# Two-layer decoder with stick-breaking and three-branch sparse attention

A Trainium2 kernel in Tile, and a series of changes to it. Each change is traced through the code, then its result is given.

Each layer projects its input with matmuls on a high and a low part of every operand, and runs a stick-breaking phase X and then a sparse-attention phase Y. TensorE keeps program order; the other engines are scheduled by Tile. A `Pacer` adds up the estimated time of the matmuls: `pump` and `until` issue the `X_FILL` or `Y_FILL` generators between attention steps, and `later` queues dependent work by due time. PSUM has two `acc` banks, four `S` banks, one `o` bank and one `tp` bank, and pools with a fixed slot count per tag hold weights and intermediates. Slots are released after the last access to a tile, which orders reuse.

## The inputs

The reference program's inputs, by name, type and shape:

~~~text
x: float32 [1, 512, 1024]
positions: int32 [1, 512]
norm_g: float32 [2, 1024]
w_in: float32 [2, 1024, 5912]
q_norm_g: float32 [2, 64]
k_norm_g: float32 [2, 3, 64]
cmp_pe: float32 [2, 2, 32, 64]
cmp_w1: float32 [2, 2, 2048, 256]
cmp_b1: float32 [2, 2, 256]
cmp_w2: float32 [2, 2, 256, 64]
w_up_a: float32 [2, 512, 1024]
w_up_b: float32 [2, 512, 1024]
w_out: float32 [2, 1024, 1024]
~~~

## The kernel

This version passes the check below. Parts that the changes do not touch are left out, as marked.

~~~python
import heapq
import math
from collections import deque
from contextlib import ExitStack
import numpy as np
import concourse.bass as bass
import concourse.tile as tile
from concourse import mybir
from concourse._compat import with_exitstack
from concourse.masks import make_identity
F32 = mybir.dt.float32
F32R = mybir.dt.float32r
BF16 = mybir.dt.bfloat16
I32 = mybir.dt.int32
AF = mybir.ActivationFunctionType
ALU = mybir.AluOpType
AX = mybir.AxisListType
PSUM = bass.MemoryType.PSUM
P = 128
S = 512
D = 1024
KD = D // P
NT = S // P
DEPTH = 2
NIN = 5912
HD = 64
C_SQ, C_SK, C_SV, C_SZ, C_NQ = 0, 512, 1024, 1536, 2048
C_KC, C_VC, C_KS, C_VS, C_KW, C_VW = 2560, 2688, 2816, 2944, 3072, 3200
C_NG, C_NZ, C_GA, C_GB = 3328, 3352, 3864, 4888
NCMP = 31
EPS = 1e-6
NEG = -1e30
VN = 280
PRIO = 300
FIRST_R = 6
N_WARM = (3, 2, 2, 3)
LAT = {'norm': 5.0, 'mlp_t': 11.0, 'mlp_w2': 5.0, 'mlp_k': 20.0, 'sb0': 3.0, 'sb': 4.5, 'ang': 1.5, 'sin': 0.5}
PRIO_SB = 600
PRIO_EV = 900
X_GAP = (3.5, 3.4)
Y_GAP = 1.5
Y_LAT = (8.5, 8.0, 8.0, 10.0)
N_GATE = 13
@with_exitstack
def kernel_body(
    ctx: ExitStack,
    tc: tile.TileContext,
    x: bass.AP,
    positions: bass.AP,
    norm_g: bass.AP,
    w_in: bass.AP,
    q_norm_g: bass.AP,
    k_norm_g: bass.AP,
    cmp_pe: bass.AP,
# ... lines 55 to 63 left out
):
    nc = tc.nc
    V, A, T, G = nc.vector, nc.scalar, nc.tensor, nc.gpsimd
    ctx.enter_context(tc.manual_schedule(engines={mybir.EngineType.PE}))
    cp = ctx.enter_context(tc.tile_pool(name="cp", bufs=1))
    hp = ctx.enter_context(tc.tile_pool(name="hp", bufs=KD))
    wraw = ctx.enter_context(tc.tile_pool(name="wraw", bufs=4))
    wsp = ctx.enter_context(tc.tile_pool(name="wsp", bufs=3))
    zp = ctx.enter_context(tc.tile_pool(name="zp", bufs=1))
    gp = ctx.enter_context(tc.tile_pool(name="gp", bufs=1))
    wk = ctx.enter_context(tc.tile_pool(name="wk", bufs=6))
    ps = ctx.enter_context(tc.tile_pool(name="ps", bufs=1, space=PSUM))
    dram = ctx.enter_context(tc.tile_pool(name="dr", bufs=1, space=bass.MemoryType.DRAM))
    def bank(tag, bufs):
        return ps.tile([P, 512], F32, tag=tag, name=tag, bufs=bufs)
    def acc_bank():
        return bank("acc", 2)
    def s_bank():
        return bank("S", 4)
    def o_bank():
        return bank("o", 1)
    def t_bank():
        return bank("tp", 1)
    gin = cp.tile([16, P], F32, name="gin")
    nc.scalar.dma_start(gin, norm_g.rearrange("l (k p) -> (l k) p", p=P))
    cst = cp.tile([P, 34], F32, name="cst")
    nc.scalar.dma_start(cst, consts_in)
    mpos_i = cp.tile([HD, 32], I32, name="mpos_i")
    V.memset(mpos_i, 0)
    for g in range(2):
        nc.gpsimd.dma_start(mpos_i[g * 32:g * 32 + NCMP],
                            bass.AP(tensor=positions.tensor, offset=positions.offset, ap=[[16, NCMP], [1, 32]]))
    identf = cp.tile([P, P], F32, name="identf")
    make_identity(nc, identf)
    identb = cp.tile([P, P], BF16, name="identb")
    V.tensor_copy(identb, identf)
    onesf = cp.tile([P, P], F32, name="onesf")
    V.memset(onesf, 1.0)
    eps_t = cp.tile([P, 1], F32, name="eps_t")
    V.memset(eps_t, EPS)
    halfpi = cp.tile([P, 1], F32, name="halfpi")
    V.memset(halfpi, math.pi / 2)
    xs = [dram.tile([KD, P, S], F32, name=f"xs{l}") for l in range(depth)]
    r_bc = cp.tile([P, S], F32, name="r_bc")
    r_col = cp.tile([P, NT], F32, name="r_col")
    cols = cp.tile([P, 32], F32, name="cols")
    with tc.high_priority(offset=3000):
        pt = t_bank()
        T.transpose(pt[:, 0:16], gin, identf[0:16, 0:16])
        V.tensor_copy(cols[:, 0:16], pt[:, 0:16])
    class H:
        pass
    def order(ins, before):
        tc.add_manual_dep(ins.ins, before.ins.name,
                          mybir.DependencyInfo(mybir.DependencyClass.NoSync, mybir.DependencyReason.DATA),
                          reason="table order")
    def load_table(name, after=()):
        ld = tc.keep_in_program_order(A.preload_act_table_set(name))
        for i in after:
            order(ld, i)
        return ld
    def load_exp_ln(after=()):
        return load_table("natural_log_exp_and_others", after)
    lns, exps, sigs = deque(maxlen=10), deque(maxlen=10), deque(maxlen=2)
    def act_ln(dst, src, **kw):
        lns.append(act_exp(dst, src, AF.Ln, **kw))
    def sigmoid_exp_ln(dst, src):
        A.activation(dst, src, AF.Abs)
        A.activation(dst, dst, AF.Exp, scale=-1.0)
        act_ln(dst, dst, bias=1.0)
        V.scalar_tensor_tensor(dst, src, 0.0, dst, op0=ALU.min, op1=ALU.subtract)
        A.activation(dst, dst, AF.Exp)
    def copy_pool(dst, src):
        G.tensor_scalar(dst, src, 1.0, 0.0, op0=ALU.mult, op1=ALU.add)
    blk = cp.tile([P, P], F32, name="blk")
# ... lines 139 to 141 left out
    nones = cp.tile([P, P], F32R, name="nones")
    V.tensor_scalar(nones, onesf, -1.0, None, op0=ALU.mult)
    scr = wk.tile([P, P], F32, tag="wk", name="scr")
    G.affine_select(scr, onesf, pattern=[[-1, P]], compare_op=ALU.is_ge, fill=0.0, base=0, channel_multiplier=1)
    ntri = cp.tile([P, P], F32R, name="ntri")
    V.tensor_scalar(ntri, scr, -1.0, None, op0=ALU.mult)
    zero = wk.tile([P, P], F32, tag="wk", name="zero")
    V.memset(zero, 0.0)
    mk_sb = cp.tile([P, P], F32, name="mk_sb")
    V.memset(mk_sb, -NEG)
    G.affine_select(mk_sb, mk_sb, pattern=[[1, P]], compare_op=ALU.is_gt, fill=NEG, base=0, channel_multiplier=-1)
    mk_n = cp.tile([P, 2, P], BF16, name="mk_n")
    mtmp2 = wk.tile([P, P], F32, tag="wk", name="mtmp2")
# ... lines 155 to 157 left out
    mk_c = cp.tile([P, NT, 32], F32, name="mk_c")
# ... lines 159 to 163 left out
    valid = cp.tile([P, NT], F32, name="valid")
    V.memset(valid, 1.0)
    G.affine_select(valid, valid, pattern=[[P, NT]], compare_op=ALU.is_ge, fill=0.0, base=-31, channel_multiplier=1)
    C1 = 6.28125
    rem = 2 * math.pi - C1
    C2 = float(np.float32(np.round(rem * 2.0 ** 21) / 2.0 ** 21))
    C3 = float(np.float32(rem - C2))
    MAGIC = 12582912.0
    def reduce_angle(ang, kt):
        V.tensor_scalar(kt, ang, 1.0 / (2 * math.pi), MAGIC, op0=ALU.mult, op1=ALU.add)
        V.tensor_scalar(kt, kt, MAGIC, None, op0=ALU.subtract)
        for c in (C1, C2, C3):
            V.scalar_tensor_tensor(ang, kt, -c, ang, op0=ALU.mult, op1=ALU.add)
        V.tensor_scalar(ang, ang, -3.1415925, 3.1415925, op0=ALU.max, op1=ALU.min)
    cos_t = cp.tile([P, S], F32, name="cos_t")
    sin_t = cp.tile([P, S], F32, name="sin_t")
    cos_m = cp.tile([HD, 32], F32, name="cos_m")
    sin_m = cp.tile([HD, 32], F32, name="sin_m")
    pe_t = cp.tile([P, DEPTH, 2, 32], F32, name="pe_t")
    vcz = cp.tile([P, 2, P], F32, name="vcz")
# ... lines 184 to 187 left out
    def act_exp(dst, src, func, **kw):
        ins = A.activation(dst, src, func, **kw)
        if sin_tab.n > 0:
            sin_tab.n -= 1
            order(ins, sin_tab.load)
        return ins
    def angles_load():
        pos_i = wk.tile([P, S], I32, tag="wk", name="pos_i")
        nc.sync.dma_start(pos_i, positions[0:1, :].to_broadcast([P, S]))
        pc.later(LAT["ang"], lambda: angles_reduce(pos_i))
    def angles_reduce(pos_i):
        V.tensor_copy(sin_t, pos_i)
# ... lines 200 to 202 left out
        mp1 = cp.tile([HD, 1], F32, name="mp1")
# ... lines 204 to 206 left out
        reduce_angle(sin_m, cos_m)
        pc.later(LAT["sin"], angles_sin)
    def angles_sin():
        A.activation(cos_t, sin_t, AF.Abs)
# ... lines 211 to 219 left out
    def finish_r(hs):
        pr = t_bank()
        T.matmul(pr, onesf, hs.ssq, start=True, stop=True)
        y0 = wk.tile([P, S], F32, tag="wk", name="ry0")
        yy = wk.tile([P, S], F32, tag="wk", name="ryy")
# ... lines 225 to 227 left out
        vv = wk.tile([P, S], F32, tag="wk", name="rvv")
        V.tensor_scalar(vv, pr, 1.0 / D, EPS, op0=ALU.mult, op1=ALU.add)
        V.tensor_mul(yy, yy, vv)
        V.tensor_scalar(yy, yy, -0.5, 1.5, op0=ALU.mult, op1=ALU.add)
        V.tensor_mul(r_bc, yy, y0)
    def finish_r_col():
        pt = t_bank()
        for i in range(NT):
            T.transpose(pt[:, i * 2:i * 2 + 1], r_bc[0:1, i * P:(i + 1) * P], identf[0:1, 0:1])
        V.tensor_copy(r_col, pt[:, 0:2 * NT].rearrange("p (i t) -> p i t", t=2)[:, :, 0])
    def split_x(hs, l, k, xk):
        hh = hp.tile([P, S], F32R, tag="hh", name="hh")
        hl = hp.tile([P, S], F32R, tag="hl", name="hl")
        gc = cols[:, l * KD + k:l * KD + k + 1]
        A.activation(hh, xk, AF.Copy, scale=gc)
        V.scalar_tensor_tensor(hl, xk, gc, hh.bitcast(F32), op0=ALU.mult, op1=ALU.subtract)
        hs.hh.append(hh)
        hs.hl.append(hl)
    def x_block(hs, l, k, xk):
        G.dma_start(xs[l][k], xk)
        sq = wk.tile([P, S], F32, tag="wk", name="xsq")
        if k == 0:
            A.activation(hs.ssq, xk, AF.Square)
        else:
            A.activation(sq, xk, AF.Square)
            V.tensor_add(hs.ssq, hs.ssq, sq)
        split_x(hs, l, k, xk)
    def new_h():
        hs = H()
        hs.hh, hs.hl = [], []
        hs.ssq = cp.tile([P, S], F32, tag="ssq", name="ssq")
        return hs
    class Pacer:
        def __init__(self):
            self.now = 0.0
            self.seq = 0
            self.due = []
            self.fill = deque()
        def tick(self, us):
            self.now += us
        def later(self, us, fn):
            self.seq += 1
            heapq.heappush(self.due, (self.now + us, self.seq, fn))
        def run_due(self, force=False):
            while self.due and (force or self.due[0][0] <= self.now):
                heapq.heappop(self.due)[2]()
                force = False
# ... lines 275 to 284 left out
        def pump(self, us):
            end = self.now + us
            while self.now < end and self.fill:
                self.step()
        def until(self, cond):
            while not cond():
                assert self.step()
        def drain(self):
            while self.step():
                pass
    pc = Pacer()
    def mm(out, lhsT, rhs, start, stop, us, **kw):
        T.matmul(out, lhsT, rhs, start=start, stop=stop, **kw)
        pc.tick(us)
    def tr(out, in_, ident):
        T.transpose(out, in_, ident)
        pc.tick(0.11)
    W = H()
    W.plan, W.raw, W.split, W.i, W.ahead, W.first = [], {}, {}, 0, 3, 3
    def w_load(i):
        key = W.plan[i]
        kind, l = key[0], key[1]
        raw = wraw.tile([P, 1120], F32, tag="raw", name="raw")
# ... lines 308 to 341 left out
    def w_split(i):
# ... lines 343 to 347 left out
        hi = wsp.tile([P, 1120], F32R, tag="hi", name="whi")[:, :n].rearrange("p (k c) -> p k c", k=rv.shape[1])
        lo = wsp.tile([P, 1120], F32R, tag="lo", name="wlo")[:, :n].rearrange("p (k c) -> p k c", k=rv.shape[1])
# ... lines 350 to 354 left out
    def w_ahead(i):
        for j in range(i, min(i + 4, len(W.plan))):
            if j not in W.raw:
                w_load(j)
        for j in range(i, min(i + W.ahead, len(W.plan))):
            if j not in W.split:
                w_split(j)
    def w_get(*key):
        i = W.i
        assert W.plan[i] == key, (W.plan[i], key)
        W.i += 1
        w_ahead(i)
        return W.split[i]
    def gemm_k(po, wh, wl, ah, al):
        n = len(ah)
        for k in range(n):
            mm(po, wh[:, k], ah[k], k == 0, False, 0.216)
            mm(po, wl[:, k], ah[k], False, False, 0.216)
            mm(po, wh[:, k], al[k], False, k == n - 1, 0.216)
    def gemm(po, wh, wl, ah, al):
        n = len(ah)
        for k in range(n):
            mm(po, wh[:, k], ah[k], k == 0, False, 0.216)
            yield
            mm(po, wh[:, k], al[k], False, False, 0.216)
            yield
        for k in range(n):
            mm(po, wl[:, k], ah[k], False, k == n - 1, 0.216)
            yield
    def proj(l, kind, c):
        wh, wl = w_get(kind, l, c)
        po = acc_bank()
        yield from gemm(po, wh, wl, hs.hh, hs.hl)
        return po
    def proj_tok(l, pieces, evac):
# ... lines 390 to 392 left out
        for i in range(NT):
            po = acc_bank()
            sl = slice(i * P, (i + 1) * P)
            for k in range(KD):
                wh, wl = (h0, h1)[k // 4]
                hh, hl = hs.hh[k][:, sl], hs.hl[k][:, sl]
                mm(po[:, :n], hh, wh[:, k % 4], k == 0, False, 0.113)
                mm(po[:, :n], hh, wl[:, k % 4], False, False, 0.113)
                mm(po[:, :n], hl, wh[:, k % 4], False, k == KD - 1, 0.113)
                yield
            evac(i, po)
    def wkt(name):
        return wk.tile([P, S], F32, tag="wk", name=name)
    def norm_rope(po, gcol, copy, done):
        xq = wkt("xq")
        sq = wkt("sq")
        with tc.high_priority(offset=PRIO_EV):
            V.tensor_mul(xq, po, r_bc)
            A.activation(sq, xq, AF.Square)
        def rest():
            pm = t_bank()
            mm(pm, blk, sq, True, True, 0.86)
            y0 = wkt("y0")
            vv = sq
            with tc.high_priority(offset=PRIO):
                act_ln(y0, pm, bias=eps_t)
                V.tensor_scalar(vv, pm, EPS, None, op0=ALU.add)
            yy = wkt("yy")
            A.activation(y0, y0, AF.Exp, scale=-0.5)
# ... lines 422 to 432 left out
            V.tensor_add(rot, xq, rot)
            done(rot)
        pc.later(LAT["norm"], rest)
    def stack_q(X, q):
        for g in range(2):
            a, b = slice(g * HD, (g + 1) * HD), slice((1 - g) * HD, (2 - g) * HD)
            A.activation(X[a, g], q[a], AF.Copy)
            V.tensor_sub(X[b, g], q[a], X[a, g].bitcast(F32))
    VS_P = [((C_SV + c * 256, 256),) for c in range(2)]
    VN_P = ((C_VS, 128), (C_VW, 152))
    def sb_plan(l, j):
        return [("col", l, C_SQ + j * P), ("col", l, C_SK + j * P)]
    def tok_plan(l, p):
        return [("tok", l, p, 0), ("tok", l, p, 1)]
    X_FILL = [('q', 0), ('sq', 1), ('sk', 1), ('cmp', 0), ('sq', 2), ('sk', 2), ('vs', 1), ('mlp', 0), ('mlp', 1), ('sq', 3),
              ('sk', 3), ('mlp', 2), ('q', 1), ('mlp', 3), ('k', 0), ('k', 1), ('vn', 0), ('q', 2), ('q', 3)]
    Y_FILL = [("z", 0), ("g", 0), ("g", 1), ("g", 2), ("g", 3), ("z", 1), ("g", 4), ("g", 5), ("z", 2),
              ("g", 6), ("g", 7), ("z", 3)] + [("g", a) for a in range(8, N_GATE)]
    G_TAGS = [("gv", 4), ("sph0", 2), ("spl0", 2), ("e", 2), ("w", 2), ("sK2", 2), ("gx", 2)]
    def gate_col(a):
        return (C_GA, C_GB)[a % 2] + a // 2 * P
    def g_tile(tag, dt=F32, n=S):
        return gp.tile([P, n], dt, tag=tag, name=tag, bufs=dict(G_TAGS)[tag])
    def fill_plan(l, kind, a):
        if kind == "vs":
            return tok_plan(l, VS_P[a])
        if kind == "vn":
            return tok_plan(l, VN_P)
        if kind == "mlp":
            return [("w1", l, 0, a), ("w1", l, 1, a)]
        if kind == "cmp":
            return [("col", l, C_KC), ("col", l, C_VC)]
        if kind == "z":
            return [("col", l, C_SZ + a * P), ("pair", l, C_NZ + a * HD)]
        if kind == "q":
            return [("pair", l, C_NQ + a * HD)]
        return [("col", l, {"sq": C_SQ + a * P, "sk": C_SK + a * P, "k": (C_KS, C_KW)[a % 2],
                            "g": gate_col(a)}[kind])]
    for l in range(depth):
        W.plan += sb_plan(l, 0) + tok_plan(l, VS_P[0])
        for kind, a in X_FILL:
            W.plan += fill_plan(l, kind, a)
        for kind, a in Y_FILL:
# ... lines 476 to 480 left out
    x_sb = [zp.tile([P, D], F32, tag=f"y{i}", name=f"x_sb{i}") for i in range(NT)]
# ... lines 482 to 485 left out
    ssc = cp.tile([P, 4, 2 * NT], F32, name="ssc")
    keep = tc.keep_in_program_order
    def first_sq(i):
        with tc.high_priority(offset=3000):
            xv = x_sb[i].rearrange("p (h s) -> p h s", h=2)
            keep(A.activation(g_tile("gx"), xv[:, 0], AF.Square, accum_out=ssc[:, 0, 2 * i:2 * i + 1]))
            keep(V.scalar_tensor_tensor(g_tile("gx"), xv[:, 1], 1.0, xv[:, 1], op0=ALU.mult, op1=ALU.mult,
                                        accum_out=ssc[:, 0, 2 * i + 1:2 * i + 2]))
    def first_tr(ks):
        pos = [s_bank() for _ in ks]
        for i in range(NT):
            if len(ks) > 1:
                for _ in range(N_WARM[i]):
                    T.matmul(warm[:, :P], onesf, onesf, start=True, stop=True)
            for po, k in zip(pos, ks):
                tr(po[:, i * P:(i + 1) * P], x_sb[i][:, k * P:(k + 1) * P], identf)
        return pos
    first_xk = []
    def first_x(k, po):
        xk = g_tile(("e", "w", "sph0", "spl0")[k % 4])
        hh = hp.tile([P, S], F32R, tag="hh", name="hh")
        hl = hp.tile([P, S], F32R, tag="hl", name="hl")
# ... lines 508 to 515 left out
    def first_r():
        q = ssc[:, 0].rearrange("p (i h) -> p i h", h=2)
        ms, y0, yy = ssc[:, 1, 0:NT], ssc[:, 2, 0:NT], ssc[:, 3, 0:NT]
        V.tensor_add(ms, q[:, :, 0], q[:, :, 1])
        V.tensor_scalar(ms, ms, 1.0 / D, EPS, op0=ALU.mult, op1=ALU.add)
        A.activation(y0, ms, AF.Ln)
        A.activation(y0, y0, AF.Exp, scale=-0.5)
# ... lines 523 to 527 left out
        for i in range(NT):
            dg = wk.tile([P, P], F32, tag="wk", name="dg")
# ... lines 530 to 532 left out
    def first_r_bc(dgs):
        po = t_bank()
        for i in range(NT):
            mm(po[:, i * P:(i + 1) * P], onesf, dgs[i], True, True, 0.214)
        A.copy(r_bc, po)
    def first_pe():
        smin = wk.tile([8, 2, HD], F32, tag="wk", name="smin")
        pein = wk.tile([P, 2, HD], F32, tag="wk", name="pein")
# ... lines 541 to 544 left out
        def first_pe_t():
            pt = t_bank()
            T.transpose(pt[:, 0:P], pein.rearrange("p a d -> p (a d)"), identf)
            T.transpose(pt[:, P:P + 8], smin.rearrange("p a d -> p (a d)"), identf[0:8, 0:8])
            V.tensor_copy(pe_t.rearrange("p l a c -> p (l a c)"), pt[:, 0:P])
            V.tensor_scalar(cols[:, 16:18], pt[:, P:P + 2], -1.0 / 16, None, op0=ALU.mult)
            V.tensor_scalar(cols[:, 18:24], pt[:, P + 2:P + 8], -0.5, None, op0=ALU.mult)
        pc.later(8.0, first_pe_t)
    for l in range(depth):
        yt = [None] * 4
        last = l == depth - 1
        with ExitStack() as lc:
            at = lc.enter_context(tc.tile_pool(name=f"at{l}", bufs=1, reuse_waits="tile"))
            sb_in, n_in, n_q = {}, {}, {}
            done = set()
            kN1 = [at.tile([P, NT, 2, P], F32R, name=f"kN1{g}") for g in range(2)]
            kN2 = at.tile([P, NT, 2, P], F32R, name="kN2")
            vN = at.tile([P, NT, VN], F32, name="vN")
            w2t = at.tile([P, 2, 2, HD], F32, name="w2t")
            gkc = at.tile([HD, HD], F32, name="gkc")
            kC = at.tile([P, 2, 2, 32], F32R, name="kC")
            f_t = [zp.tile([P, 8, P], F32, tag=f"y{2 + hf}", name=f"f_t{hf}") for hf in range(2)]
            f_v = [f.rearrange("p k (a g c) -> p k a g c", a=2, g=2) for f in f_t]
            def prep_vs(c):
                def evac_s(i, po):
                    with tc.high_priority(offset=PRIO_EV):
                        V.tensor_scalar(vS[i][:, c * 256:(c + 1) * 256], po[:, :256], r_col[:, i:i + 1], None,
                                        op0=ALU.mult)
                yield from proj_tok(l, VS_P[c], evac_s)
                done.add(("vs", c))
            def prep_vn():
                def evac_n(i, po):
                    with tc.high_priority(offset=PRIO_EV):
                        A.activation(vN[:, i], po[:, :VN], AF.Copy, scale=r_col[:, i:i + 1])
                yield from proj_tok(l, VN_P, evac_n)
                vg = wk.tile([P, NT, VN - 256], F32, tag="wk", name="vg")
                V.tensor_copy(vg, vN[:, :, 256:])
                sigmoid_exp_ln(vN[:, :, 256:], vg)
                done.add("vn")
            def prep_cmp():
                for f in f_v:
# ... lines 586 to 602 left out
            def prep_k(b):
                po = yield from proj(l, "col", (C_KS, C_KW)[b])
                def fin(kk):
                    kv = kk.rearrange("p (i k) -> p i k", i=NT)
                    for g in range(2):
                        gs = slice(g * HD, (g + 1) * HD)
                        A.activation(kN1[g][gs, :, b], kv[gs], AF.Copy)
                        V.tensor_copy(kN1[g][(1 - g) * HD:(2 - g) * HD, :, b], kv[gs])
                        V.tensor_sub(kN2[gs, :, b], kv[gs], kN1[g][gs, :, b].bitcast(F32))
                    done.add(("k", b))
                norm_rope(po, cols[:, 18 + 3 * l + 1 + b:18 + 3 * l + 2 + b], A.copy, fin)
            mlp = H()
            def prep_mlp(q):
                wm = [w_get("w1", l, a, q) for a in range(2)]
                if q == 0:
                    mlp.u = at.tile([P, 256], F32, name="mlp_u")
                    b1t = wk.tile([P, 256], F32, tag="wk", name="b1t")
                    for a in range(2):
                        nc.sync.dma_start(b1t[a * HD:(a + 1) * HD], cmp_b1[l, a:a + 1].to_broadcast([HD, 256]))
                        nc.sync.dma_start(w2t[:, a], cmp_w2[l, a].rearrange("(t p) d -> p t d", p=P))
                    nc.sync.dma_start(gkc, k_norm_g[l, 0:1].to_broadcast([HD, HD]))
                    mlp.acc = b1t
                po = acc_bank()
                for k in range(4):
                    kc = q * 4 + k
                    for a in range(2):
                        mm(po[a * HD:(a + 1) * HD, :256], f_t[kc // 8][:, kc % 8, a * HD:(a + 1) * HD],
                           wm[a][:, k], k == 0, k == 3, 0.44)
                        yield
                with tc.high_priority(offset=PRIO_EV):
                    V.tensor_add(mlp.u, po[:, :256], mlp.acc)
                mlp.acc = mlp.u
                if q == 3:
                    mlp_act()
            def mlp_act():
                with tc.high_priority(offset=PRIO_SB):
                    u1 = mlp.u
                    s1 = g_tile("e", n=256)
                    sigmoid_exp_ln(s1, u1)
                    V.tensor_mul(u1, u1, s1)
                    pc.later(LAT["mlp_t"], lambda: mlp_t(u1))
            def mlp_t(u1):
                with tc.high_priority(offset=PRIO_SB):
                    pt = t_bank()
                    for t in range(2):
                        tr(pt[:, t * P:(t + 1) * P], u1[:, t * P:(t + 1) * P], identf)
                    ht = g_tile("w", n=256).rearrange("p (t c) -> p t c", t=2)
                    V.tensor_copy(ht.rearrange("p t c -> p (t c)"), pt[:, :256])
                    hv2 = g_tile("w", n=256).rearrange("p (t a c) -> p t a c", t=2, a=2)
                    for t in range(2):
                        V.tensor_copy(hv2[:, t], ht[:, t:t + 1, HD:P].to_broadcast([P, 2, HD]))
                    pc.later(LAT["mlp_w2"], lambda: mlp_w2(ht, hv2))
            def mlp_w2(ht, hv2):
                with tc.high_priority(offset=PRIO_SB):
                    pt = t_bank()
                    for t in range(2):
                        mm(pt[0:HD, 0:HD], ht[:, t, 0:HD], w2t[:, 0, t], t == 0, t == 1, 0.2, skip_group_check=True)
                    for t in range(2):
                        mm(pt[:, HD:P], hv2[:, t].rearrange("p a c -> p (a c)"), w2t[:, 1, t], t == 0, t == 1, 0.2,
                           skip_group_check=True)
                    kc_t = at.tile([HD, HD], F32, name="kc_t")
                    V.tensor_copy(kc_t, pt[0:HD, 0:HD])
                    for i2 in range(2):
                        for g in range(2):
                            rs = slice(i2 * HD + g * 32, i2 * HD + g * 32 + 32)
                            V.tensor_copy(vcz[rs, i2, g * HD:(g + 1) * HD], pt[rs, HD:P])
                    ksq = at.tile([HD, HD], F32, name="ksq")
                    ksv = at.tile([HD, 4], F32, name="ksv")
                    A.activation(ksq, kc_t, AF.Square, accum_out=ksv[:, 0:1])
                    V.tensor_scalar(ksv[:, 0:1], ksv[:, 0:1], 1.0 / HD, EPS, op0=ALU.mult, op1=ALU.add)
                    A.activation(ksv[:, 1:2], ksv[:, 0:1], AF.Ln)
                    A.activation(ksv[:, 1:2], ksv[:, 1:2], AF.Exp, scale=-0.5)
# ... lines 675 to 679 left out
                    kr = at.tile([HD, 2, HD], F32, name="kr")
# ... lines 681 to 686 left out
                    V.tensor_copy(kr[:, 1], kr[:, 0])
                    pc.later(LAT["mlp_k"], lambda: mlp_k(kr))
            def mlp_k(kr):
                with tc.high_priority(offset=PRIO_SB):
                    pt = t_bank()
# ... lines 692 to 694 left out
                    for g in range(2):
                        a, b = slice(g * HD, (g + 1) * HD), slice((1 - g) * HD, (2 - g) * HD)
                        V.tensor_sub(kC[a, g, 1], ptv[a, g], kC[a, g, 0].bitcast(F32))
                        V.memset(kC[b, g, 1].bitcast(F32), 0.0)
                    done.add("cmp")
            def sb_tiles(j):
                R = H()
                R.sX = px.tile([P, 2, S], F32R, tag="sX", name="sX", bufs=2)
                R.sK1 = px.tile([P, 2, S], F32R, tag="sK1", name="sK1", bufs=2)
                R.sK2 = g_tile("sK2", F32R)
                return R
            def sb_evac_q(R, po):
                q = wkt("q")
                with tc.high_priority(offset=PRIO_EV):
                    V.scalar_tensor_tensor(q, po, 0.125, r_bc, op0=ALU.mult, op1=ALU.mult)
                    stack_q(R.sX, q)
# ... lines 711 to 719 left out
            def proj_sbq(j):
                sb_in[j] = sb_tiles(j)
                po = yield from proj(l, "col", C_SQ + j * P)
                sb_evac_q(sb_in[j], po)
            def proj_sbk(j):
                po = yield from proj(l, "col", C_SK + j * P)
                sb_evac_k(sb_in[j], po)
                pc.later(LAT["sb"], lambda: done.add(("sb", j)))
            def set_nX(j, q):
                nX = at.tile([P, 2, S], F32R, tag="nX", name="nX", bufs=2)
                stack_q(nX, q)
                n_in[j] = nX
            def proj_nq(j):
                po = yield from proj(l, "pair", C_NQ + j * HD)
                def fin(q):
                    if j < 2:
                        set_nX(j, q)
                    else:
                        n_q[j] = g_tile("gx")
                        V.tensor_copy(n_q[j], q)
                    done.add(("q", j))
                norm_rope(po, cols[:, 16 + l:17 + l], A.copy, fin)
            def proj_z(j):
                zt = py.tile([P, 2, S], F32, tag="P", name="zt", bufs=5)
# ... lines 744 to 747 left out
                sg = py.tile([P, 2, S], F32, tag="P", name="sg", bufs=5)
# ... lines 749 to 751 left out
                if j == 0:
                    order(th, tanh_table)
                if ("o", j) in done:
                    V.scalar_tensor_tensor(zt, sg, 1.0, zt, op0=ALU.add, op1=ALU.mult)
                    V.scalar_tensor_tensor(yt[j], yt[j], 0.5, zt, op0=ALU.mult, op1=ALU.mult)
                else:
                    V.scalar_tensor_tensor(yt[j][:, 1], sg[:, 1], 1.0, zt[:, 1], op0=ALU.add, op1=ALU.mult)
                    V.scalar_tensor_tensor(zt[:, 0], sg[:, 0], 1.0, zt[:, 0], op0=ALU.add, op1=ALU.mult)
                    V.scalar_tensor_tensor(yt[j][:, 0], yt[j][:, 0], 0.5, zt[:, 0], op0=ALU.mult, op1=ALU.mult)
                done.add(("z", j))
            gates = {}
            g_tags = [t for t, b in G_TAGS for _ in range(b)]
            def proj_g(a):
                po = yield from proj(l, "col", gate_col(a))
                g = g_tile(g_tags[a])
                with tc.high_priority(offset=PRIO_EV):
                    V.tensor_mul(g, po, r_bc)
                gates[a] = g
            def sb_qk(t):
                j, kb = t // NT, NT - 1 - t % NT
                R = sb_in[j]
# ... lines 773 to 775 left out
                for h, z in enumerate(zb):
                    mm(z[:, :n], R.sK1[:, h, ks], R.sX[:, h, kb * P:], True, False, n * .00043)
                for h, z in enumerate(zb):
                    gs = slice(h * HD, (h + 1) * HD)
                    mm(z[:, :n], R.sK2[gs, ks], R.sX[gs, h, kb * P:], False, True, n * .00043)
                with tc.high_priority(offset=PRIO_SB):
                    for h in range(2):
# ... lines 783 to 789 left out
                        sp = [g_tile(f"sp{t}0", F32R) if kb == 0 else px.tile([P, n], F32R, tag=f"sp{t}{kb}", name="sp", bufs=2)
# ... lines 791 to 795 left out
            def sb_cs(t):
                j, kb = t // NT, NT - 1 - t % NT
                R = sb_in[j]
                n = S - kb * P
                R.w[kb] = []
                for h in range(2):
                    z = R.z[kb][h]
                    for kk in (kb + 1, kb) if kb < NT - 1 else (kb,):
                        off = (kk - kb) * P
                        for u in range(2):
                            mm(z[:, off:n], ntri if kk == kb else nones, R.sp[h, kk][u], False,
                               kk == kb and u == 1, 0.04 + (n - off) * .00034, skip_group_check=True)
                    w = g_tile("w")
                    with tc.high_priority(offset=PRIO_SB):
                        act_exp(w[:, :n], z[:, :n], AF.Exp)
                    R.w[kb].append(w)
                if 0 < kb < NT - 1:
                    for h in range(2):
                        sb_sum(R, h, kb, n - P)
            def sb_sum(R, h, kb, n):
                (h0, l0), (h1, l1) = R.sp[h, kb], R.sp[h, kb + 1]
                h0, l0 = h0[:, P:], l0[:, P:]
                tt = wk.tile([P, 2, 256], F32, tag="wk", name="sum")
# ... lines 819 to 825 left out
            def sb_pv(t):
                j, kb = t // NT, NT - 1 - t % NT
                R = sb_in[j]
# ... lines 829 to 835 left out
                if kb == 0:
                    yt[j] = zp.tile([P, 2, S], F32, tag=f"y{j}", name="y")
                    A.activation(yt[j][:, 0], R.o, AF.Copy)
            def cmp_qk(j):
# ... lines 840 to 847 left out
                sc = py.tile([P, NT, 2, 32], F32, tag="sc", name="sc", bufs=1)
                st = py.tile([P, 3, NT, 2], F32, tag="st", name="st", bufs=2)
# ... lines 850 to 862 left out
            def cmp_t(sc):
                pt = t_bank()
                scf = sc.rearrange("p i g c -> p (i g c)")
                for t in range(2):
                    tr(pt[:, t * P:(t + 1) * P], scf[:, t * P:(t + 1) * P], identf)
                pcT = py.tile([P, 2, P], F32, tag="pcT", name="pcT", bufs=1)
                A.activation(pcT.rearrange("p t q -> p (t q)"), pt[:, :256], AF.Copy)
                return pcT
            def cmp_pv(pcT):
                o = o_bank()
                for i in range(NT):
                    mm(o[:, i * P:(i + 1) * P], vcz[:, i % 2], pcT[:, i // 2], i == 0, False, 0.22,
                       skip_group_check=True)
                return o
            def n_halves(i):
                return [(0, min(2, i + 1))] + ([(2, i + 1)] if i > 1 else [])
            def nsa_qk(j, i):
                nX = n_in[j]
                qs = slice(i * P, (i + 1) * P)
                nk = i + 1
                halves = n_halves(i)
                nh = len(halves)
                pr = [py.tile([P, NT, 2, P], F32, tag="P", name="pr", bufs=5) for _ in range(2)]
                mx = py.tile([P, 2, 2, 2], F32, tag="mx", name="mx", bufs=3)
                dn = py.tile([P, 2, 2, 2], F32, tag="dn", name="dn", bufs=3)
                rc = py.tile([P, 2, 2], F32, tag="rc", name="rc", bufs=3)
                sb = [[s_bank() for _ in halves] for _ in range(2)]
                for hf, (a, b) in enumerate(halves):
                    w = (b - a) * 256
                    for g in range(2):
                        mm(sb[g][hf][:, :w], nX[:, g, qs], kN1[g][:, a:b].rearrange("p k t c -> p (k t c)"),
                           True, False, w * .00043)
                    for g in range(2):
                        gs = slice(g * HD, (g + 1) * HD)
                        mm(sb[g][hf][:, :w], nX[gs, g, qs], kN2[gs, a:b].rearrange("p k t c -> p (k t c)"),
                           False, b < nk, w * .00043)
                for g in range(2):
                    mm(sb[g][-1][:, w - 256:w], identb, mk_n.rearrange("p t c -> p (t c)"), False, True, 0.11)
                for g in range(2):
                    sbk = []
                    for hf, (a, b) in enumerate(halves):
                        sbk.append(sb[g][hf][:, :(b - a) * 256].rearrange("p (k t c) -> p t k c", t=2, c=P))
                        V.tensor_reduce(mx[:, hf, g], sbk[-1], axis=AX.XY, op=ALU.max, negate=True)
                    if nh == 2:
                        V.tensor_tensor(mx[:, 0, g], mx[:, 0, g], mx[:, 1, g], op=ALU.min)
                    for hf, (a, b) in enumerate(halves):
                        for t in range(2):
                            exps.append(A.activation(pr[g][:, a:b, t], sbk[hf][:, t], AF.Exp,
                                                     bias=mx[:, 0, g, t:t + 1], accum_out=dn[:, hf, g, t:t + 1]))
                    if nh == 2:
                        V.tensor_add(dn[:, 0, g], dn[:, 0, g], dn[:, 1, g])
                    V.reciprocal(rc[:, g], dn[:, 0, g])
                    V.tensor_mul(rc[:, g], rc[:, g],
                                 vN[:, i, 264:280].rearrange("p (t g r) -> p t g r", t=2, g=2)[:, :, g, j])
                    for t in range(2):
                        V.tensor_scalar(pr[g][:, :nk, t], pr[g][:, :nk, t], rc[:, g, t:t + 1], None, op0=ALU.mult)
                return pr
            def nsa_pv(o, pr, i, gap):
# ... lines 921 to 923 left out
                def pv(kb, pT):
                    for t in range(2):
                        for g in range(2):
                            mm(o[g * HD:(g + 1) * HD, qs], vN[:, kb, t * P + g * HD:t * P + (g + 1) * HD],
                               pT[:, g, t], False, kb == nk - 1 and t == 1, 0.115, skip_group_check=True)
                for kb in range(nk):
                    pt = t_bank()
# ... lines 931 to 934 left out
                    pT = py.tile([P, 2, 2, P], F32, tag="pT", name="pT", bufs=3)
# ... lines 936 to 944 left out
                pv(*pend)
            fills = {"sq": proj_sbq, "sk": proj_sbk, "vs": prep_vs, "cmp": lambda a: prep_cmp(), "k": prep_k,
                     "mlp": prep_mlp, "vn": lambda a: prep_vn(), "q": proj_nq, "g": proj_g, "z": proj_z}
            eng.copy = copy_pool if l > 0 else A.copy
            with ExitStack() as lx:
                px = lx.enter_context(tc.tile_pool(name=f"px{l}", bufs=1, reuse_waits="tile"))
                vS = [g_tile("gv") for _ in range(NT)]
                R = sb_in[0] = sb_tiles(0)
# ... lines 953 to 962 left out
                def first_mm(k, u, part=(0, 1)):
                    wh, wl = pq[u]
                    if 0 in part:
                        mm(po[u], wh[:, k], hs.hh[k], k == 0, False, 0.216)
                        mm(po[u], wl[:, k], hs.hh[k], False, False, 0.216)
                    if 1 in part:
                        mm(po[u], wh[:, k], hs.hl[k], False, k == KD - 1, 0.216)
                if l == 0:
                    for k, b in enumerate(pos4):
# ... lines 972 to 1008 left out
                sb_evac_k(R, po[1])
                pc.later(LAT["sb0"], lambda: done.add(("sb", 0)))
                pc.fill.append(prep_vs(0))
                pc.fill.extend([fills[kind](a) for kind, a in X_FILL])
                NS = 4 * NT
                for t in range(NS + 2):
                    if t >= 2:
                        pc.until(lambda: ("vs", (t - 2) // (2 * NT)) in done)
                        sb_pv(t - 2)
                    if t < NS:
                        j = t // NT
                        pc.until(lambda: ("sb", j) in done)
                        R = sb_in[j]
                        if t % NT == 0:
                            R.sp, R.z, R.w = {}, {}, {}
                        sb_qk(t)
                    pc.pump(X_GAP[0])
                    if 1 <= t <= NS:
                        sb_cs(t - 1)
                    pc.pump(X_GAP[1])
                pc.until(lambda: "cmp" in done and "vn" in done and ("k", 1) in done and ("q", 1) in done)
            with ExitStack() as ly:
                py = ly.enter_context(tc.tile_pool(name=f"py{l}", bufs=1, reuse_waits="tile"))
                pc.fill.extend([fills[kind](a) for kind, a in Y_FILL])
                sc = cmp_qk(0)
                pr = {0: nsa_qk(0, 0)}
                ready = pc.now + Y_LAT[0]
                for u in range(16):
                    j, i = u // NT, u % NT
                    pc.pump(ready - pc.now)
                    if u == 0:
                        pcT = cmp_t(sc)
                    if u < 15:
                        j2 = (u + 1) // NT
                        pc.until(lambda: j2 in n_in)
                        pr[u + 1] = nsa_qk(j2, (u + 1) % NT)
                        ready = pc.now + Y_LAT[(u + 1) % NT]
                        if i == 2 and j < 2:
                            pc.until(lambda: ("q", j + 2) in done)
                            set_nX(j + 2, n_q[j + 2])
                    if i == 0:
                        o = cmp_pv(pcT)
                    nsa_pv(o, pr.pop(u), i, Y_GAP)
                    if i == 2 and j < 3:
                        pc.until(lambda: j + 1 in n_in)
                        sc = cmp_qk(j + 1)
                    if i == 3:
                        if ("z", j) in done:
                            V.scalar_tensor_tensor(yt[j][:, 1], o, 0.5, yt[j][:, 1], op0=ALU.mult, op1=ALU.mult)
                        else:
                            A.activation(yt[j][:, 1], o, AF.Copy)
                        done.add(("o", j))
                        if j < 3:
                            pcT = cmp_t(sc)
                pc.drain()
        eng.copy = A.copy
        with ExitStack() as lc:
            up = lc.enter_context(tc.tile_pool(name=f"up{l}", bufs=1, reuse_waits="tile"))
            yh, yl = [], []
            for b in range(2):
                for j in range(4):
                    th = up.tile([P, S], F32R, name=f"yh{b}{j}")
                    tl = up.tile([P, S], F32R, name=f"yl{b}{j}")
# ... lines 1072 to 1075 left out
            def run(g):
                try:
                    while True:
                        next(g)
                except StopIteration as e:
                    return e.value
# ... lines 1082 to 1085 left out
            for m in range(KD):
# ... lines 1087 to 1097 left out
                if m < 4:
                    t2 = zp.tile([P, 2, S], F32R, tag=f"y{m}", name="m")
                    th, tl = t2[:, 0], t2[:, 1]
                else:
                    th = up.tile([P, S], F32R, name=f"mh{m}")
                    tl = up.tile([P, S], F32R, name=f"ml{m}")
# ... lines 1104 to 1121 left out
                    def store(n=n, xk=xk):
                        pt = s_bank()
                        for i in range(NT):
                            tr(pt[:, i * P:(i + 1) * P], xk[:, i * P:(i + 1) * P], identf)
                        xo2 = g_tile("w").rearrange("p (i c) -> p i c", i=NT)
                        A.activation(xo2.rearrange("p i c -> p (i c)"), pt, AF.Copy)
                        nc.sync.dma_start(out[0].rearrange("(i p) c -> p i c", p=P)[:, :, n * P:(n + 1) * P], xo2)
# ... lines 1129 to 1135 left out
_INS = ['x', 'positions', 'norm_g', 'w_in', 'q_norm_g', 'k_norm_g', 'cmp_pe', 'cmp_w1', 'cmp_b1', 'cmp_w2',
        'w_up_a', 'w_up_b', 'w_out']
_OUTS = [((1, S, D), 'float32')]
def shape_constants():
    inv = (10000.0 ** (-np.arange(32) / 32.0)).astype(np.float32)
    c = np.zeros((P, 34), np.float32)
    c[:, 0] = inv[np.arange(P) % 32]
    c[:, 1] = np.where(np.arange(P) % HD < 32, -1.0, 1.0)
    c[:, 2:] = inv
    return c
def kernel(**inputs):
    import concourse.bacc as _bacc
    from concourse.bass_utils import run_bass_kernel_spmd as _run
    nc = _bacc.Bacc("TRN2", target_bir_lowering=False, num_devices=1)
    arrays, args = {}, []
    given = [(n, np.ascontiguousarray(inputs[n])) for n in _INS] + [("consts", shape_constants())]
    for name, a in given:
        arrays[f"in_{name}_dram"] = a
        args.append(nc.dram_tensor(f"in_{name}_dram", a.shape, mybir.dt.from_np(a.dtype), kind="ExternalInput").ap())
    for i, (shape, dtype) in enumerate(_OUTS):
        dt = mybir.dt.from_np(np.dtype(dtype))
        args.append(nc.dram_tensor(f"out_{i}_dram", shape, dt, kind="ExternalOutput").ap())
# ... lines 1158 to 1162 left out
~~~

## The check

Each version is built for the chip and then run in the instruction-level simulator with its race detector on. The run must end, and the outputs must be finite and agree with the reference within bounds. A version can fail by a data race (a PSUM bank conflict among them), a semaphore race, a deadlock, NaN or inf, wrong values, a read of memory that it has not written, or a refusal by the build. The simulator fills memory that was never written with NaN and refuses most reads of bytes that still belong to an earlier tile. Tile gives a tile its slot at its first write; tiles of one tag take their slots in the order in which the code first writes them, while other ready work may be reordered; a deadlock over slots is found when the kernel is built.

## Change 1, to the kernel above

~~~diff
--- before.py
+++ after.py
@@ -34,7 +34,7 @@
 PRIO = 300
 FIRST_R = 6
 N_WARM = (3, 2, 2, 3)
-LAT = {'norm': 5.0, 'mlp_t': 11.0, 'mlp_w2': 5.0, 'mlp_k': 20.0, 'sb0': 3.0, 'sb': 4.5, 'ang': 1.5, 'sin': 0.5}
+LAT = {'norm': 5.0, 'mlp_t': 6.5, 'mlp_w2': 3.5, 'mlp_k': 16.0, 'sb0': 3.0, 'sb': 4.5, 'ang': 1.5, 'sin': 0.5}
 PRIO_SB = 600
 PRIO_EV = 900
 X_GAP = (3.5, 3.4)
@@ -658,7 +658,7 @@
                     for t in range(2):
                         mm(pt[0:HD, 0:HD], ht[:, t, 0:HD], w2t[:, 0, t], t == 0, t == 1, 0.2, skip_group_check=True)
                     for t in range(2):
-                        mm(pt[:, HD:P], hv2[:, t].rearrange("p a c -> p (a c)"), w2t[:, 1, t], t == 0, t == 1, 0.2,
+                        mm(pt[:, HD:P], hv2[:, t].rearrange("p a c -> p (a c)"), w2t[:, 1, t], False, t == 1, 0.2,
                            skip_group_check=True)
                     kc_t = at.tile([HD, HD], F32, name="kc_t")
                     V.tensor_copy(kc_t, pt[0:HD, 0:HD])
@@ -1026,7 +1026,7 @@
                     if 1 <= t <= NS:
                         sb_cs(t - 1)
                     pc.pump(X_GAP[1])
-                pc.until(lambda: "cmp" in done and "vn" in done and ("k", 1) in done and ("q", 1) in done)
+                pc.until(lambda: "cmp" in done and "vn" in done and ("k", 1) in done and ("q", 3) in done)
             with ExitStack() as ly:
                 py = ly.enter_context(tc.tile_pool(name=f"py{l}", bufs=1, reuse_waits="tile"))
                 pc.fill.extend([fills[kind](a) for kind, a in Y_FILL])
~~~

The change shortens three `LAT` entries, makes start False throughout the second matmul group of `mlp_w2`, and ends the X phase on `("q", 3)`. Two things are to be checked: whether the written-bits of `pt[:, HD:P]` are clear on all 128 partitions when that group begins, and whether `ht` and `hv2` get their `w` slots from `sb_pv` matmuls issued before PE work needing them.

`pt` lies in the single `tp` bank. PSUM — Partial Sum Buffer of the Trainium skill states that a start clears the bank's written-bits in the quadrants it writes, so the start in `pt[0:HD, 0:HD]` covers partitions 0 to 63. Partitions 64 to 127 keep what the previous `tp` tile left. `mlp_t` is due 6.5 after `('mlp', 3)`. Among the matmuls of `('k', 0)` (24 × 0.216 = 5.18) fall the `rest` of `('q', 1)` (0.86), `sb_qk(12)` (0.22) and `sb_cs(11)` (1.54), so it ends after `mlp_t`. Its `rest` comes 5.0 later, `mlp_w2` 3.5 after `mlp_t`. The previous tile is that of `mlp_t`, whose second transpose clears all 128 partitions and sets only columns 128 to 255.

`sb_cs` fills both `w` slots for the next `sb_pv`. With `mlp_t` in `pc.pump(X_GAP[1])`, `mlp_w2` is due 0.22 + 3.5 = 3.72 after that pump's start, past 3.4 and so behind `sb_pv`. In `pc.pump(X_GAP[0])` the slots are free, and `mlp_w2` is issued before the ticks of `sb_cs` plus 3.4 have passed.

Verdict: it passes the check.

Result: the version passed the check.

## Change 2, on top of change 1

~~~diff
--- before.py
+++ after.py
@@ -444,8 +444,7 @@
         return [("col", l, C_SQ + j * P), ("col", l, C_SK + j * P)]
     def tok_plan(l, p):
         return [("tok", l, p, 0), ("tok", l, p, 1)]
-    X_FILL = [('q', 0), ('sq', 1), ('sk', 1), ('cmp', 0), ('sq', 2), ('sk', 2), ('vs', 1), ('mlp', 0), ('mlp', 1), ('sq', 3),
-              ('sk', 3), ('mlp', 2), ('q', 1), ('mlp', 3), ('k', 0), ('k', 1), ('vn', 0), ('q', 2), ('q', 3)]
+    X_FILL = [('q', 0), ('sq', 1), ('sk', 1), ('sq', 2), ('sk', 2), ('cmp', 0), ('q', 1), ('mlp', 0), ('vs', 1), ('mlp', 1), ('sq', 3), ('sk', 3), ('k', 0), ('mlp', 2), ('q', 2), ('mlp', 3), ('k', 1), ('q', 3), ('vn', 0)]
     Y_FILL = [("z", 0), ("g", 0), ("g", 1), ("g", 2), ("g", 3), ("z", 1), ("g", 4), ("g", 5), ("z", 2),
               ("g", 6), ("g", 7), ("z", 3)] + [("g", a) for a in range(8, N_GATE)]
     G_TAGS = [("gv", 4), ("sph0", 2), ("spl0", 2), ("e", 2), ("w", 2), ("sK2", 2), ("gx", 2)]
@@ -1044,7 +1043,6 @@
                         pr[u + 1] = nsa_qk(j2, (u + 1) % NT)
                         ready = pc.now + Y_LAT[(u + 1) % NT]
                         if i == 2 and j < 2:
-                            pc.until(lambda: ("q", j + 2) in done)
                             set_nX(j + 2, n_q[j + 2])
                     if i == 0:
                         o = cmp_pv(pcT)
~~~

The change reorders `X_FILL`, from which `W.plan` is also built, and drops the wait on `("q", j + 2)` before `set_nX`. Two things are to be checked: whether every `prep_mlp` matmul reading `f_t` is issued before any PE work that depends on `yt[2]` or `yt[3]` taking its slot, and whether `n_q[j + 2]` is always set when `set_nX` reads it.

`f_t[0]` and `f_t[1]` hold tags `y2` and `y3`. `prep_mlp` reads `f_t[kc // 8]` with `kc = q * 4 + k`, so `('mlp', 0)` and `('mlp', 1)` read the first, the other two the second. `yt[2]` is first written in `sb_pv(11)`, called at t = 13. Both early fills stand before `('sk', 3)`, and t = 12 passes `pc.until(lambda: ("sb", j) in done)` with j = 3, so their matmuls come first. `yt[3]` is written at t = 17, after which X issues only fills and queued work and does not end before `"cmp"`, which follows `('mlp', 3)`.

`('q', 2)` stands before `('q', 3)`, and each reaches `fin` through a `rest` due 5.0 later, taken in heap order. X ends on `("q", 3)`, so both `n_q` entries, in two `gx` slots, exist before Y.

`mlp_t` is due 6.5 after `('mlp', 3)`, `mlp_w2` at about 10.22, and the `rest` of `('k', 1)` past 5.18 + 0.86 + 5.0 = 11.04. The transposes of `mlp_t` thus leave columns `HD:P` clear. By the ticks `('mlp', 3)` ends in the first pump of t = 13, so both calls lie between `sb_pv(12)` and `sb_pv(13)`.

Verdict: it passes the check.

Result: the version passed the check.

## Change 3, on top of change 2

~~~diff
--- before.py
+++ after.py
@@ -34,12 +34,13 @@
 PRIO = 300
 FIRST_R = 6
 N_WARM = (3, 2, 2, 3)
-LAT = {'norm': 5.0, 'mlp_t': 6.5, 'mlp_w2': 3.5, 'mlp_k': 16.0, 'sb0': 3.0, 'sb': 4.5, 'ang': 1.5, 'sin': 0.5}
+LAT = {'norm': 5.0, 'mlp_t': 9.0, 'mlp_w2': 3.5, 'mlp_k': 16.0, 'sb0': 3.8, 'sb': 4.5, 'ang': 1.5, 'sin': 0.5}
 PRIO_SB = 600
 PRIO_EV = 900
 X_GAP = (3.5, 3.4)
 Y_GAP = 1.5
-Y_LAT = (8.5, 8.0, 8.0, 10.0)
+F_GAP = ((6.0, 8.0), (5.0, 7.0))
+Y_LAT = (7.3, 6.9, 6.9, 8.8)
 N_GATE = 13
 @with_exitstack
 def kernel_body(
@@ -101,6 +102,8 @@
     V.memset(onesf, 1.0)
     eps_t = cp.tile([P, 1], F32, name="eps_t")
     V.memset(eps_t, EPS)
+    lneps = cp.tile([P, 1], F32, name="lneps")
+    V.memset(lneps, math.log(EPS))
     halfpi = cp.tile([P, 1], F32, name="halfpi")
     V.memset(halfpi, math.pi / 2)
     xs = [dram.tile([KD, P, S], F32, name=f"xs{l}") for l in range(depth)]
~~~

The change lengthens `LAT['mlp_t']` and `LAT['sb0']`, shortens `Y_LAT`, and adds the constant `F_GAP` and the tile `lneps`. Two things are to be checked: whether `ht` and `hv2` get their `w` slots from `sb_pv` matmuls issued before PE work needing them, and whether `pr`, `zt` and `sg` can share the five `P` slots without a circular wait under the new order.

`('mlp', 3)` ends in the first pump of t = 13, and 9.0 later lies in the first pump of t = 14. There `sb_pv(12)` has freed both `w` slots, and `mlp_w2` is issued in the second pump, before `sb_pv(13)`. The `w` slots hold.

`Y_LAT` moves only `ready`; `nsa_qk` for u + 1 still precedes `nsa_pv` for u. Two `pr` pairs and `zt` fill five slots, `nsa_pv` frees a pair, and VectorE finishes `zt` and `sg`. The `P` slots hold.

The bank of `mlp_w2` decides. Its first group starts on partitions 0 to 63 only, and the second passes False. `('k', 1)` needs 5.18; with the `rest` of `('q', 2)` 0.86, `sb_cs(12)` 0.33, `sb_qk(14)` 0.66 and the short `sb_pv(12)`, its own `rest` is due just after 12.03. That is after `mlp_t` and before `mlp_w2`, due past 9.0 + 0.22 + 3.5 = 12.72. `mm(pm, blk, sq, True, True, 0.86)` sets every bit of the `tp` bank, so `pt[HD:P, HD:P]` adds onto bytes of that `pm`. A chip would sum wrongly too.

Verdict: it reads memory that it has not written, or goes out of bounds.

Result: the version read memory that it had not written, or went out of bounds.

~~~text
RuntimeError: Attempt to read data for psum tensor tp_2087 (id: 81) accessed memory that's potentially conflicting with
  - tp_2063 (line 79, id: 80)
~~~

## Change 4, to the kernel above

~~~diff
--- before.py
+++ after.py
@@ -658,7 +658,7 @@
                     for t in range(2):
                         mm(pt[0:HD, 0:HD], ht[:, t, 0:HD], w2t[:, 0, t], t == 0, t == 1, 0.2, skip_group_check=True)
                     for t in range(2):
-                        mm(pt[:, HD:P], hv2[:, t].rearrange("p a c -> p (a c)"), w2t[:, 1, t], t == 0, t == 1, 0.2,
+                        mm(pt[:, HD:P], hv2[:, t].rearrange("p a c -> p (a c)"), w2t[:, 1, t], False, t == 1, 0.2,
                            skip_group_check=True)
                     kc_t = at.tile([HD, HD], F32, name="kc_t")
                     V.tensor_copy(kc_t, pt[0:HD, 0:HD])
~~~

The change passes False instead of `t == 0` as start for the `mlp_w2` matmuls that write `pt[:, HD:P]`. Two things are to be checked: whether the written-bits of `pt[HD:P, HD:P]` are clear when the first of these matmuls runs, and whether the start of the group in `pt[0:HD, 0:HD]` leaves those of `pt[0:HD, HD:P]` clear as well.

The group in `pt[0:HD, 0:HD]` writes partitions 0 to 63. PSUM — Partial Sum Buffer of the Trainium skill states that a start clears the written-bits of the bank only in the quadrants written, so partitions 64 to 127 keep the bits of the previous tile in the one `tp` bank. `mlp_t` is due 11.0 after `('mlp', 3)`, `mlp_w2` 0.22 + 5.0 after that. `('k', 0)` follows with 24 × 0.216 = 5.18 and takes in the `rest` of `('q', 1)`, 0.86, plus X work (`sb_pv(10)`, `sb_qk(12)` 0.22 and `sb_cs(11)` 1.54), less than 11.0 in all. Its own `rest`, 5.0 after its end, is due past 11.04, behind `mlp_t`. As `('k', 0)` ends before `mlp_t` runs, that `rest` precedes `mlp_w2`. `mm(pm, blk, sq, True, True, 0.86)` writes 128 partitions by 512 columns and sets every bit. In `pt[HD:P, HD:P]` they are set, not clear.

In `pt[0:HD, HD:P]` the first group's start has cleared the bits, and its matmuls set only columns `0:HD`. This half is overwritten.

The upper half reads and adds bytes that belong to `pm`. On a chip, rows 64 to 127 copied into `vcz` would be wrong.

Verdict: it reads memory that it has not written, or goes out of bounds.

Result: the version read memory that it had not written, or went out of bounds.

~~~text
RuntimeError: Attempt to read data for psum tensor tp_1952 (id: 75) accessed memory that's potentially conflicting with
  - tp_1882 (line 78, id: 73)
~~~

## Change 5, on top of change 2

~~~diff
--- before.py
+++ after.py
@@ -657,7 +657,7 @@
                     for t in range(2):
                         mm(pt[0:HD, 0:HD], ht[:, t, 0:HD], w2t[:, 0, t], t == 0, t == 1, 0.2, skip_group_check=True)
                     for t in range(2):
-                        mm(pt[:, HD:P], hv2[:, t].rearrange("p a c -> p (a c)"), w2t[:, 1, t], False, t == 1, 0.2,
+                        mm(pt[:, HD:P], hv2[:, t].rearrange("p a c -> p (a c)"), w2t[:, 1, t], t == 0, t == 1, 0.2,
                            skip_group_check=True)
                     kc_t = at.tile([HD, HD], F32, name="kc_t")
                     V.tensor_copy(kc_t, pt[0:HD, 0:HD])
~~~

The change passes `t == 0` instead of False as start for the `mlp_w2` matmuls that write `pt[:, HD:P]`. Two things are to be checked: whether the group in `pt[0:HD, 0:HD]` has finished accumulating, with its data kept for `kc_t`, when this start clears the bank's written-bits, and whether the first matmul overwrites every row of `pt[:, HD:P]` that is copied into `vcz`.

Both matmuls into `pt[0:HD, 0:HD]` stand in the loop before the one that changes, and the second has stop at `t == 1`. PE is in `tc.manual_schedule`, so they are issued first, and matmuls complete in program order. PSUM — Partial Sum Buffer of the Trainium skill states that a start clears bits, not data, over the bank in the quadrants written. After it only one more matmul goes to this tile, into columns `HD:P`. Nothing adds to `pt[0:HD, 0:HD]` again, and `V.tensor_copy(kc_t, pt[0:HD, 0:HD])` finds the finished sums.

The stationary operand `hv2[:, t]` has 2 × 64 = 128 columns, so the output `pt[:, HD:P]` covers all 128 partitions by 64 columns. The start at t = 0 clears all four quadrants and overwrites each of these elements, whatever the earlier `tp` tile left. At t = 1 the bits are set and the product is added. The four `rs` slices of 32 rows read partitions 0 to 127 of these columns. The ticks are unchanged, so the PE order and slots stay those of the version it starts from.

Verdict: it passes the check.

Result: the version passed the check.
